# A change to a kernel

A Trainium2 kernel in raw Bass. Each change is traced through the code before it is run; then its result is given, and at the end why.

## The inputs

From the reference program:

~~~python
D_MODEL = 1024
BATCH = 1
SEQ = 512
DEPTH = 1
SSM_HEADS = 16
SSM_HEAD_DIM = 64
SSM_D_INNER = SSM_HEADS * SSM_HEAD_DIM
SSM_GROUPS = 2
SSM_STATE = 128
SSM_CONV_DIM = SSM_D_INNER + 2 * SSM_GROUPS * SSM_STATE
GDN_HEADS = 8
GDN_HEAD_K = 128
GDN_HEAD_V = 128
GDN_K_DIM = GDN_HEADS * GDN_HEAD_K
GDN_V_DIM = GDN_HEADS * GDN_HEAD_V
GDN_QKV_DIM = 2 * GDN_K_DIM + GDN_V_DIM
CONV_K = 4
CHUNK = 64
FFN_HIDDEN = -(-8 * D_MODEL // (3 * 256)) * 256
EPS = 1e-6
IN_SPLIT_SIZES = (SSM_D_INNER, SSM_CONV_DIM, SSM_HEADS,
                  GDN_QKV_DIM, GDN_V_DIM, GDN_HEADS, GDN_HEADS,
                  D_MODEL, D_MODEL)
IN_DIM = sum(IN_SPLIT_SIZES)
IN_SPLIT_IDX = tuple(int(i) for i in np.cumsum(IN_SPLIT_SIZES)[:-1])
_first_inputs = first_inputs
_narrow_inputs = first_inputs
HEAD_DIM = 64
RWKV_HEADS = 8
D_RWKV = RWKV_HEADS * HEAD_DIM
DECAY_LORA = 64
ICLR_LORA = 64
DECAY_SCALE = 0.606531
GN_EPS = 64e-5
ATT_HEADS = 8
D_ATT = ATT_HEADS * HEAD_DIM
def setup_inputs(seed=0):
    out = dict(first_inputs(seed))
    for name, value in second_inputs(seed + 1).items():
        if name != "x":
            out[name + "_2"] = value
    for name, value in third_inputs(seed + 2).items():
        if name != "x":
            out[name + "_3"] = value
    return out
def setup_inputs(seed=0):
    import zlib
    import numpy as np
    out = dict(_drawn_inputs(seed))
    spreads = {}
    factors = {'ssm_d': 3.338,
     'norm_w_2': 2.877,
     'w0_2': 3.382,
     'w_up_2': 3.684,
     'a0_2': 3.372,
     'a_up_2': 7.892,
     'k_k_2': 7.904,
     'r_k_2': 3.453,
     'gn_w_2': 6.388,
     'gn_b_2': 6.539,
     'q_gain_2': 8.0,
     'k_gain_2': 8.0,
     'w_b_out_2': 2.73,
     'ffn1_norm_3': 3.192,
     'mix_norm_3': 3.055,
     'a_ln_gain_3': 8.0,
     'a_ln_bias_3': 8.0,
     'a_b_s_3': 3.826,
     'b_q_norm_3': 6.55,
     'b_k_norm_3': 7.897,
     'b_lambda_q1_3': 64.0,
     'b_lambda_q2_3': 200.0,
     'b_lambda_k2_3': 8.0,
     'b_subln_3': 13.289,
     'ffn2_norm_3': 3.156}
    for name, (base, spread) in spreads.items():
        noise = np.random.default_rng([zlib.crc32(name.encode()), seed]).standard_normal(out[name].shape)
        drawn = base * np.exp(spread * noise) if base else spread * noise
        out[name] = __import__('jax').numpy.asarray(drawn.astype(out[name].dtype))
    for name, factor in factors.items():
        out[name] = (out[name] * factor).astype(out[name].dtype)
    return out
~~~

## The kernel

This version passes the check below. Parts that the changes do not touch are left out, as marked.

~~~python
import itertools
import math
from collections import namedtuple
import numpy as np
import concourse.bass as bass
from concourse import mybir
from contextlib import ExitStack
F32 = mybir.dt.float32
F32R = mybir.dt.float32r
I32 = mybir.dt.int32
ALU = mybir.AluOpType
ACT = mybir.ActivationFunctionType
AX = mybir.AxisListType
MUL, ADD, SUB, MAX, MIN = ALU.mult, ALU.add, ALU.subtract, ALU.max, ALU.min
NEG = -1.0e30
DECAY_SCALE = 0.606531
LAM_INIT = 0.8 - 0.6 * math.exp(-0.3 * 0)
# ... lines 18 to 49 left out
    at, n = {}, 0
    for k, v in c.items():
        at[k] = (n, n + v.shape[1])
# ... lines 53 to 75 left out
class Signal:
    def __init__(self, sem):
        self.sem, self.n, self.when, self.table = sem, 0, {}, None
    def begin(self):
        self.table, self.when, self.n = self.when if self.when else None, {}, 0
    def up(self, *event):
        self.n += 1
        if event:
            self.when[event] = self.n
        return self.sem, 1
    def now(self):
        return self.sem, self.n
    def at(self, *event):
        if self.table is None:
            return self.sem, 0
        return self.sem, self.table[event]
# ... lines 92 to 100 left out
    def wait_ge(self, sem, value):
        if value > self.had.get(id(sem), 0):
            self.had[id(sem)] = value
            if self.eng is not None:
                self.eng.wait_ge(sem, value)
# ... lines 106 to 111 left out
def v3(ap):
# ... lines 113 to 137 left out
IQ, IK, IX_RL, IX_X = (22, 23, 24, 25), 26, (27, 28), 29
RS0, RS1 = 30, 47
M2 = tuple(range(64, 72))
GG2 = (26, 27, 28, 29, RS0 + 9, RS0 + 10, RS0 + 11, RS0 + 12)
# ... lines 142 to 147 stand in the diff
G_LD, G_BS, G_WS, G_VT, G_T = (60, 61), 62, (63, 64), (65, 66, 67, 68), (69, 70, 71)
NB = (7, 7, 7, 6, 7, 7, 7)
# ... lines 150 to 156 stand in the diff
    q, k, v = QKV[h % 3]
    GS[h] = Head(*xyz, f"gw{h % 2}", q=q, k=k, v=v, dec=a[0], qe=a[1], kb=a[2], d=a[3], e=a[4], p=a[5], nb=f"nb{h % 2}")
    s = GS[h]
    INV["g", h] = Inversion(U=s.kb, L=s.q, d=s.d, e=s.e, p=s.p, bx=s.X, by=s.Y, bz=s.Z, levels=3)
for p in range(4):
    b, xyz = (RS0, RS1)[p % 2], ((2, 3, 4), (5, 6, 7))[p % 2]
    RP[p] = Duo(*xyz, f"gw{p % 2}", r=b, k=b + 1, v=b + 2, lw=b + 3, a=b + 4, c=b + 5, kk=b + 6, m=b + 7, W=b + 8,
                 sq=b + 16, mat=((b + 9, b + 9, b + 3, b + 5), (b + 10, b + 10, b + 8, b + 16)),
                 tok=(b + 13, b + 14, b + 15), inv=(b + 11, b + 12), z=b + 4, rs=b + 1, y=b + 2, g=b + 3, rr=b + 5,
                 w8=f"w8{p % 2}")
    for hh in range(2):
# ... lines 168 to 179 stand in the diff
             nb0=4, nb1=4, w80=8, w81=8, aw0=64, aw1=64, ac0=4, ac1=4)
SMALL.update({k: PAT[k][1] - PAT[k][0] for k in HALVES})
NORM_OF = dict.fromkeys(("s_z", "s_xbc", "small", "g_qkv", "g_z", "gate_s", "gate_g"), 0)
NORM_OF.update(ff_in=1, f1g=4, f1u=4, in3=5, f2g=6, f2u=6)
NORM_OF.update(dict.fromkeys(("pa", "qkv2", "gb", "iq", "ik", "iw", "gm"), 3))
TAG = dict(p_ssm="yssm", p_gdn="ygdn", w_out="m1", ff_dn="hid0", a_out="yr", b_out="yd", w_o="m2", f1d="hid1", a_proj="yg",
           b_proj="ydiff", b_proj2="ydiff2", out3="m3", f2d="hid2")
H0, H1 = tuple(range(0, 16, 2)), tuple(range(1, 16, 2))
PAIR = {
# ... lines 189 to 209 left out
def rm_bank(q, hh, i):
    return (q.X, q.Z)[hh] if i == 0 else ((q.X, q.Y), (q.Z, q.X), (q.Y, q.Z))[i - 1][hh]
SEG = {k: [[(x[0], float(x[1:])) for x in part.split("|")] for part in v.split()] for k, v in dict(
    dense="p1.36|s.25|g.58", sums="p.4 v1.0 s.4", xd="p.44 v.72", bt="p.44 s.6", cb="p.89 v.69", st0="v1.0", st="p.85 v1.3",
    ch="p.25 v.69", che="s1.75", cm="v.75|g1.2", sz="s.6 v.69", sy="p1.2 v1.6", sn1="s.62", sn1p="p.89", sn2="v2.7", sn2p="p.47", sn3="v.74",
    pair="s.63 v.77", hq="s1.23", hqp="p1.78", hn="v2.9", hnp="p.95", hn2="v1.4", hg="p.25 v1.4 s1.2", hb="p.25 v1.7",
    hu="p1.78 v1.4", i0="p.44 s.6 v1.7", il="p1.49 s.6|v.69", ip="p.89 v.69", it="p.44 s.6", iq="g1.3", im="p.89 v.69",
    in_="p1.43 v1.1", hk="p.87 v2.4", hs1="p.24 v.35", hs2="p.24 s.28", hs3="p.5 v.33", ho="s1.21", hop="p.89", hon="v2.7",
    hos="p.47", ho2="v1.43", hz="s.6 v.69", conv="s.6 v2.3", conv2="s.63 v.69", gate="s.6", branch="v1.05", part="v1.4", sh="s.6 v.74", wd="s.63",
    ru="p.53 s1.38", r1="v3.1 s.63", r1p="p.89", r2="v2.4", r2p="p.9", r3="v2.0", r3p="p.86", r3b="v1.3", r4="v4.3|s1.9",
    rm="p.95 v1.4", rt="p.44 s.6", rz="g.6", s1="p.45 s.27", s2="p.33 v.29", s4="p.45 v1.05", s3="p.55", ry1a="s.6",
# ... lines 221 to 227 stand in the diff
IDLE_ONLY = ("ixt",)
OPENERS = ("dense", "ixw", "ixs", "gvt", "gs")
def tiles(name, j, *after):
    return [("dense", name, j, c) for c in range(-(-WTS[name][1] // CH))] + list(after)
# ... lines 232 to 281 left out
def after(s, last):
    out = AFTER[s[0]](*s[1:]) if s[0] in AFTER else [last] if last else []
    if s[0] == "sa" and s[2] == "d" and s[1]:
        out = out + [("ixt", s[1], 15, 16)]
    return out
# ... lines 287 to 316 left out
def merge(chains, *fills):
    out, end, n = [], {}, [0] * len(fills)
    left = [list(c) for c in chains]
    now = dict(p=0.0, v=0.0, s=0.0, g=0.0)
    opened, freed = [0], {}
    last = {}
# ... lines 323 to 325 left out
    def put(s, when):
        if s[0] in OPENERS and (s[0] != "dense" or s[3] == 0):
            opened[0] += 1
            when = max(when, freed.get(opened[0] % 2, 0.0))
        for part in SEG.get(s[0], ()):
# ... lines 331 to 335 left out
            when = max(ends)
# ... lines 337 to 344 left out
    while any(a < len(f) for a, f in zip(n, fills)) or any(left):
# ... lines 346 to 361 left out
        if pick is not None and (inside is None or pick[5][0] not in OPENERS):
            _, when, _, i, u, s = pick
            for x in u if isinstance(u, list) else [u]:
                when = put(x, max(when, now["p"]) if x[0] == "dense" else when)
            left[i].remove(u)
            continue
        when = now["p"]
        while n[k] < len(fills[k]):
            when = put(fills[k][n[k]], when)
# ... lines 371 to 395 left out
def rwkv_pair(p):
# ... lines 397 to 402 left out
    return out + [("ry1a", p), ("ry1", p), ("ry2a", p), ("ry2", p), ("ry2n", p),
                  tiles("pa", 13 + p, ("sh", 13 + p, RP[p].g), ("rg", p)), ("ry3p", p), ("ry3", p), ("pair", "yr", p)]
def attention(u):
    return [("av",) + u, ("an1",) + u, ("an1p",) + u, ("an2",) + u, ("an2p",) + u, ("an3",) + u]
def dsa_job(f):
    u = ("d", f)
    out = attention(u)
    for qb in range(4):
        out += [("sa", qb) + u] + [(kind, m, qb) + u for kind in ("sb", "sc") for m in range(2)] + [("sd", qb) + u]
    return out + [("do_", f), ("pair", "yd", f)]
def diff_head(h):
    u = ("f", h)
# ... lines 415 to 421 stand in the diff
def residual(name, n):
    out = []
    norms = () if n is None else (2, 3) if n == 2 else (n,)
    for j in range(8):
        piece = tiles(name, j)
        out += piece[:-1] + ([("nsum", m, 6) for m in norms] if j == 7 else []) + piece[-1:] + [("res", name, j)]
        out += [("xg", n, j)] if n in (1, 4, 6) else []
        for m in norms:
            out += [("sq", m, j)] + ([("acc", m, j)] if 1 <= j <= 6 else [])
    return out + ([] if norms else [("store", j) for j in range(8)])
# ... lines 432 to 447 left out
def gated(name, gname, g0, x, m=None, gates=True):
    out = []
    for j in range(8):
        if gates:
            out += tiles(gname, g0 + j, ("gate", gname, g0 + j, x[j]))
        out += tiles(name, j, ("branch", name, j, gname, g0 + j, x[j], m and m[j]))
    return out
# ... lines 455 to 457 left out
def order():
    O = [("begin",), ("ada0",), ("halves",)]
# ... lines 460 to 462 left out
    def channel(g):
        out = []
        for F in range(4 * g, 4 * g + 4):
            after = [(k, F + 1, hh) for k in ("ch", "che") for hh in range(2)] if F % 4 < 3 else []
# ... lines 467 to 475 left out
    chain = [tiles("small", 0)] + [("sums", n) for n in range(5)]
# ... lines 477 to 506 left out
    O += [("pair", "m2", j) for j in range(8)] + wide(residual("w_o", 4))
    O += ffn(1, "f1d", 5)
    O += norm(5, [("load", "gmlp"), ("load", "diff")]) + [("rope", 0), ("rope", 1), ("lam",), ("gw",)]
    O += [s for j in range(4) for s in tiles("in3", 20 + j, ("gv", j), ("gvt", j))]
    mlp = [("gn", m) for m in range(4)] + [("gnn",)] + [("gn2", m) for m in range(4)]
    for f in range(4):
        mlp += [tiles("in3", 16 + f, ("gu", f)), ("gs", f), ("pair", "yg", f)]
    gates = [s for j in range(8) for s in tiles("in3", 8 + j, ("gate", "in3", 8 + j, GG3[j]))]
    rest = gated("a_proj", "in3", 0, M3) + gates
    rest += [s for j in range(8) for s in tiles("b_proj", j, ("part", "b_proj", j, "in3", 8 + j, GG3[j], M3[j]))]
# ... lines 517 to 524 stand in the diff
    return [("pool", tuple(range(7)))] + steps + [("pool", (0, 1))]
def order_of_panels(steps):
    panel = [(name, j, k0, min(k0 + 8, WTS[name][1])) for kind, name, j, c in (s for s in steps if s[0] == "dense")
             for k0 in (CH * c,) if k0 % 8 == 0]
# ... lines 529 to 541 left out
    bank, before, had, pool, n = {}, {}, {}, (0, 1), 0
# ... lines 543 to 574 left out
def build(nc, D, out):
    with ExitStack() as stack:
# ... lines 577 to 580 left out
        CN, PC, X = sbuf("CN", [128, NCN]), sbuf("PC", [128, NPC]), sbuf("X", [128, 8, 512])
        sm = sbuf("sm", [128, 576])
        W = [sbuf(f"W{i}", [128, 1024]) for i in range(NW)]
        R = [sbuf(f"R{i}", [128, 2048], F32R) for i in range(NH)]
        base = -(-nc.sbuf_base // 32) * 32
        sbuf("tiles", [128, NT * 512])
        tile = [nc.alloc_sbuf_tensor_at(f"t{i}", [128, 512], F32, offset=base + 2048 * i)[:, :] for i in range(NT)]
        rounded = [nc.alloc_sbuf_tensor_at(f"u{i}", [128, 512], F32R, offset=base + 2048 * i)[:, :] for i in range(NT)]
        bank = [stack.enter_context(nc.psum_tensor(f"bank{i}", [128, 512], F32))[:, :] for i in range(8)]
        small, n = {}, 0
# ... lines 591 to 594 left out
        parts = dict(nw=sr[:, 0:8], gw0=sr[:, 8:24], gw1=sr[:, 24:40])
        def t(i):
            return tile[i]
        def r(i):
            return rounded[i]
        def C(name):
            a, b = CAT[name]
            return CN[:, a:b]
        def P(name, j=0):
            return PC[:, PAT[name][0] + j:PAT[name][0] + j + 1]
# ... lines 605 to 613 left out
        s_l = {k: semaphore(f"s_load_{k}") for k in ("up", "gmlp", "diff")}
# ... lines 615 to 693 left out
        def tensor(e, w):
# ... lines 695 to 702 left out
            def dense(name, j, c):
# ... lines 704 to 707 left out
                for k in range(CH * c, min(CH * c + CH, KT)):
# ... lines 709 to 712 left out
                    hi, lo = operand(name, k)
# ... lines 714 to 722 left out
            def token_sum(b, x, n, first, last):
                one = C("blk")[:, 0:128:64] if n == 2 else C("ones")[:, 0:1]
                for m in range(4):
                    i = e.matmul(b[:, m * n:m * n + n], x[:, m * 128:m * 128 + 128], one, start=first and m == 0,
                                 stop=last and m == 3, skip_group_check=True)
                return i
            def spread(b, hi, lo):
                for m in range(4):
                    for part in (hi, lo):
                        i = e.matmul(b[:, m * 128:m * 128 + 128], part[:, m:m + 1].to_broadcast([128, 128]), CR[:, 0:128],
                                     start=part is hi, stop=part is lo)
                return i
# ... lines 735 to 965 left out
            def ixs(qb, h):
                W_ = 128 * (qb + 1)
# ... lines 968 to 1022 left out
            def s1(p, c):
                q = RP[p]
                tl, sc = c // 2, slice(c * 64, c * 64 + 64)
# ... lines 1026 to 1038 left out
            def s2(p, c):
                q = RP[p]
                sc = slice(c * 64, c * 64 + 64)
# ... lines 1042 to 1055 left out
            def s3(p, c):
                q = RP[p]
                tl, sc = c // 2, slice(c * 64, c * 64 + 64)
# ... lines 1059 to 1070 left out
            def ry1(p):
                q = RP[p]
                w.wait_ge(*RW.act.at("y", p))
                e.matmul(bank[q.X], C("blk"), t(q.y), start=True, stop=True).then_inc(*RW.pe.up("my", p))
            def ry2(p):
                q = RP[p]
                w.wait_ge(*RW.act.at("sqy", p))
                token_sum(bank[q.Y], t(q.sq), 2, True, True).then_inc(*RW.pe.up("ysum", p))
            def ry3p(p):
                q = RP[p]
                w.wait_ge(*RW.dve.at("nyy", p))
                spread2(bank[q.Z], small[q.nw][:, 16:24]).then_inc(*RW.pe.up("ry", p))
            def av(*u):
                q = AS[u]
                w.wait_ge(*AT.act.at("got", q.name, q.jv))
# ... lines 1086 to 1088 left out
            def an1p(*u):
# ... lines 1090 to 1094 left out
                token_sum(bank[q.X][:, 8:16], t(q.e[1]), 2, False, True).then_inc(*AT.pe.up("sum", u))
            def an2p(*u):
                q = AS[u]
                w.wait_ge(*AT.dve.at("ny", u))
                spread2(bank[q.X], small[q.nw][:, 32:40]).then_inc(*AT.pe.up("rq", u))
                spread2(bank[q.Y], small[q.nw][:, 40:48]).then_inc(*AT.pe.up("rk", u))
            def sa(qb, *u):
                q = AS[u]
                W_ = 128 * (qb + 1)
                w.wait_ge(*AT.dve.at("k", u))
                if qb:
                    w.wait_ge(*AT.act.at("et", u, 1 if u[0] == "d" else 0, qb - 1))
# ... lines 1107 to 1111 left out
            def sc(m, qb, *u):
# ... lines 1113 to 1117 left out
                i.then_inc(*AT.pe.up("et", u, m, qb))
            def sd(qb, *u):
                q = AS[u]
                heads = ((0, slice(0, 64)), (1, slice(64, 128))) if u[0] == "d" else ((0, slice(0, 128)),)
                w.wait_ge(*AT.act.at("et", u, heads[-1][0], qb))
# ... lines 1123 to 1127 left out
            def gvt(j):
                w.wait_ge(*GM.act.at("got", "in3", 20 + j))
                transpose4(opened("gvt", j), t(G_T[j % 3])).then_inc(*GM.pe.up("vt", j))
            def gs(f):
# ... lines 1132 to 1134 left out
                for m in range(4):
                    for hh in range(2):
                        g = 2 * f + hh
                        i = e.matmul(b[64 * hh:64 * hh + 64, m * 128:m * 128 + 128], t(G_VT[m])[:, g * 64:g * 64 + 64],
                                     v3(t(G_WS[g // 4]))[:, g % 4, :], start=True, stop=True)
                i.then_inc(*GM.pe.up("sp", f))
            def fr(h):
                q = AS["f", h]
                w.wait_ge(*AT.dve.at("q", ("f", h)))
                e.matmul(bank[q.X], C("rot"), t(q.q), start=True, stop=True).then_inc(*DF.pe.up("rot", h, 0))
                w.wait_ge(*AT.dve.at("kn", ("f", h)))
# ... lines 1146 to 1160 stand in the diff
        def vector(e, w):
            def newton(g, x, xc, y, v, mult=1.0):
                big = 3.4028234e38
                w.wait_ge(*g.now())
                e.tensor_scalar(xc, x, big, None, MIN).then_inc(*g.up())
                w.wait_ge(*g.now())
                e.tensor_scalar(y.bitcast(I32), xc.bitcast(I32), 1, None, ALU.logical_shift_right).then_inc(*g.up())
                w.wait_ge(*g.now())
                e.tensor_scalar(y.bitcast(I32), y.bitcast(I32), -1, 0x5F3759DF, MUL, ADD).then_inc(*g.up())
                for _ in range(3):
                    w.wait_ge(*g.now())
                    e.tensor_tensor(v, y, xc, MUL).then_inc(*g.up())
                    w.wait_ge(*g.now())
                    e.scalar_tensor_tensor(out=v, in0=v, scalar=-0.5, in1=y, op0=MUL, op1=MUL).then_inc(*g.up())
                    w.wait_ge(*g.now())
                    e.scalar_tensor_tensor(out=y, in0=v, scalar=1.5, in1=y, op0=ADD, op1=MUL).then_inc(*g.up())
                w.wait_ge(*g.now())
                e.scalar_tensor_tensor(out=y, in0=x, scalar=big, in1=y, op0=ALU.is_le, op1=MUL).then_inc(*g.up())
# ... lines 1179 to 1185 stand in the diff
                w.wait_ge(*g.now())
                e.tensor_scalar(y.bitcast(I32), xc.bitcast(I32), 1, None, ALU.logical_shift_right).then_inc(*g.up())
                w.wait_ge(*g.now())
                e.tensor_scalar(y.bitcast(I32), y.bitcast(I32), -1, 0x5F3759DF, MUL, ADD).then_inc(*g.up())
                for i in range(3):
                    w.wait_ge(*g.now())
                    e.tensor_tensor(v, y, xc, MUL).then_inc(*g.up())
                    w.wait_ge(*g.now())
                    e.scalar_tensor_tensor(out=v, in0=v, scalar=-0.5, in1=y, op0=MUL, op1=MUL).then_inc(*g.up())
# ... lines 1195 to 1201 stand in the diff
                w.wait_ge(*g.now())
                e.scalar_tensor_tensor(out=hi, in0=v, scalar=1.5, in1=xc, op0=ADD, op1=MUL).then_inc(*g.up())
                e.scalar_tensor_tensor(out=y, in0=v, scalar=1.5, in1=xc, op0=ADD, op1=MUL).then_inc(*g.up())
                w.wait_ge(*g.now())
                e.tensor_tensor(lo, y, hi.bitcast(F32), SUB).then_inc(*g.up())
            def acc(n, k):
                w.wait_ge(*NM.act.at("sq", n, k))
# ... lines 1209 to 1212 left out
            def rms2():
                q = small["gw0"]
                hi, lo = parts["gw0"][:, 0:8], parts["gw0"][:, 8:16]
                w.wait_ge(*NM.pe.at("sum", 2, 7))
# ... lines 1217 to 1219 left out
                w.wait_ge(*NM.pe.at("sum", 3, 7))
# ... lines 1221 to 1225 left out
            def rms(n):
                q = small["nw"]
                w.wait_ge(*NM.pe.at("sum", n, 7))
# ... lines 1229 to 1231 left out
            def h(n, k):
                if k < 8:
# ... lines 1234 to 1236 left out
                    if k >= 3:
                        w.wait_ge(*NM.act.at("hi", n, k - 3))
                        w.wait_ge(*(NM.dve if k % 2 or n == 3 else NM.pool).at("lo", n, k - 3))
                    e.scalar_tensor_tensor(out=t(SQ[k % 3]), in0=X[:, k, :], scalar=gain(n, k), in1=bank[NB[n]], op0=MUL,
                                           op1=MUL).then_inc(*NM.dve.up("h", n, k))
                if k and (k % 2 or n == 3):
                    w.wait_ge(*NM.act.at("hi", n, k - 1))
                    if n == 3:
                        e.scalar_tensor_tensor(out=r(2 * k - 1), in0=t(SQ[(k - 1) % 3]), scalar=small["mod"][:, k - 1:k],
                                               in1=r(2 * k - 2).bitcast(F32), op0=ADD, op1=SUB).then_inc(*NM.dve.up("lo", n, k - 1))
                    else:
                        e.tensor_tensor(r(2 * k - 1), t(SQ[(k - 1) % 3]), r(2 * k - 2).bitcast(F32),
                                        SUB).then_inc(*NM.dve.up("lo", n, k - 1))
            def xg(n, k):
                w.wait_ge(*NM.act.at("hi", n, k))
                e.scalar_tensor_tensor(out=r(2 * k + 1), in0=X[:, k, :], scalar=gain(n, k), in1=r(2 * k).bitcast(F32), op0=MUL,
                                       op1=SUB).then_inc(*NM.dve.up("lo", n, k))
# ... lines 1254 to 1257 left out
            def pair(tag, k):
                src, hi, lo = PAIR[tag]
                w.wait_ge(*PR.act.at("hi", tag, k))
                e.tensor_tensor(r(lo[k]), t(src[k]), r(hi[k]).bitcast(F32), SUB).then_inc(*PR.dve.up("lo", tag, k))
            def ffg(f, j):
                name, j0 = FFN[f][0], FFN[f][1]
                w.wait_ge(*PN.pe.at("dense", name, j0 + j))
                w.wait_ge(*NM.act.at("rb", FFN[f][4]))
                if j >= 4:
                    w.wait_ge(*PR.dve.at("lo", f"hid{f}", j - 4))
# ... lines 1268 to 1280 left out
            def res(name, j):
                scale = small["hm"][:, j:j + 1] if name == "w_o" else None if name == "ff_dn" else 0.5
# ... lines 1283 to 1307 left out
            def sums(n):
# ... lines 1309 to 1311 left out
                def after(i, *name):
                    i.then_inc(*SU.dve.up(*name))
                    w.wait_ge(*SU.dve.now())
# ... lines 1315 to 1454 left out
            def hn(h):
# ... lines 1456 to 1461 left out
                hi, lo = parts[q.nw][:, 0:8], parts[q.nw][:, 8:16]
# ... lines 1463 to 1553 left out
            def part(name, j, gname, gj, x, m):
# ... lines 1555 to 1562 left out
                e.tensor_tensor(t(m), t(m), s, ADD).then_inc(*BR.dve.up("part", name, j))
            def branch(name, j, gname, gj, x, m):
# ... lines 1565 to 1617 left out
            def ixs(qb, h):
                W_ = 128 * (qb + 1)
# ... lines 1620 to 1629 left out
            def ixt(qb, r0, r1):
                W_ = 128 * (qb + 1)
# ... lines 1632 to 1662 left out
            def r3(p):
                q = RP[p]
                m, k, a, r_ = (t(x) for x in (q.m, q.k, q.a, q.r))
# ... lines 1666 to 1678 left out
            def r4(p):
                q = RP[p]
                kk, m, k, a, r_, c, lw, W_ = (t(x) for x in (q.kk, q.m, q.k, q.a, q.r, q.c, q.lw, q.W))
# ... lines 1682 to 1703 left out
            def s2(p, c):
# ... lines 1705 to 1769 left out
            def sa(qb, *u):
                q = AS[u]
                W_ = 128 * (qb + 1)
# ... lines 1773 to 1782 left out
            def sb(m, qb, *u):
                q = AS[u]
                W_ = 128 * (qb + 1)
# ... lines 1786 to 1799 left out
                    e.tensor_scalar(c[:, 3:4], c[:, 3:4], small["lam"][:, 2:3], None, MUL).then_inc(*AT.dve.up())
# ... lines 1801 to 1815 left out
            def gw():
# ... lines 1817 to 1828 left out
            def gnn():
# ... lines 1830 to 1834 left out
            def gn2(m):
# ... lines 1836 to 1841 left out
            def gs(f):
# ... lines 1843 to 1851 left out
            def rope(n):
# ... lines 1853 to 1856 left out
                big = 12582912.0
                def after(i, *name):
                    i.then_inc(*DF.dve.up(*name))
                    w.wait_ge(*DF.dve.now())
# ... lines 1861 to 1872 left out
                after(e.tensor_scalar(o, o, 3.1415925, -3.1415925, MIN, MAX), "rope", n)
            def lam():
# ... lines 1875 to 1884 left out
                e.tensor_scalar(c[:, 2:3], c[:, 2:3], LAM_INIT, None, SUB).then_inc(*DF.dve.up("lam"))
            def fr(h):
                q = AS["f", h]
                for n, x, b, tmp in ((0, q.q, q.X, q.e[0]), (1, q.k, q.Y, q.e[1])):
                    w.wait_ge(*DF.pe.at("rot", h, n))
                    w.wait_ge(*DF.act.at("rope", 1))
                    w.wait_ge(*AT.pe.at("sum", ("f", h)))
                    e.tensor_tensor(t(tmp), bank[b], t(ROPE_S), MUL).then_inc(*DF.dve.up())
                    e.tensor_tensor(t(x), t(x), t(ROPE_C), MUL).then_inc(*DF.dve.up())
                    w.wait_ge(*DF.dve.now())
                    i = e.tensor_tensor(t(x), t(x), t(tmp), ADD)
                    if n:
# ... lines 1897 to 1935 stand in the diff
        def scalar(e, w):
            def split(q):
                key = RPANELS[q]
# ... lines 1939 to 1943 left out
                e.activation(R[q % NH][:, 0:n], W[p % NW][:, 0:n], ACT.Copy).then_inc(*PN.act.up("hi", key))
            def sq(n, k):
                w.wait_ge(*x_ready(n, k))
                if n == 0:
                    if k >= 3:
                        w.wait_ge(*NM.pe.at("sum", n, k - 3))
                    e.activation(t(SQ[k % 3]), X[:, k, :], ACT.Square).then_inc(*NM.act.up("sq", n, k))
                else:
                    if k >= 3:
                        w.wait_ge(*NM.dve.at("acc", n, k - 2))
                    e.activation(t(SA[n][1 + k % 2 if k else 0]), X[:, k, :], ACT.Square,
                                 scale=P("final_norm_w", k) if n == 3 else 1.0).then_inc(*NM.act.up("sq", n, k))
            def h(n, k):
                if k < 8:
                    w.wait_ge(*NM.dve.at("h", n, k))
                    if n == 3:
                        e.activation(r(2 * k), t(SQ[k % 3]), ACT.Identity,
                                     bias=small["mod"][:, k:k + 1]).then_inc(*NM.act.up("hi", n, k))
                    else:
                        e.activation(r(2 * k), t(SQ[k % 3]), ACT.Copy).then_inc(*NM.act.up("hi", n, k))
            def rb(n):
                w.wait_ge(*NM.pe.at("r", n))
                e.activation(t(RB), bank[NB[n]], ACT.Copy).then_inc(*NM.act.up("rb", n))
            def xg(n, k):
                w.wait_ge(*x_ready(n, k))
                e.activation(r(2 * k), X[:, k, :], ACT.Copy, scale=gain(n, k)).then_inc(*NM.act.up("hi", n, k))
            def pair(tag, k):
                src, hi, lo = PAIR[tag]
                for x in ready(tag, k):
                    w.wait_ge(*x)
                e.activation(r(hi[k]), t(src[k]), ACT.Copy).then_inc(*PR.act.up("hi", tag, k))
            def ffg(f, j):
# ... lines 1976 to 1979 left out
                e.activation(t(FT[j % 2]), t(FS[j % 4]), ACT.Tanh, scale=0.5).then_inc(*FF.act.up("t", f, j))
# ... lines 1981 to 1994 left out
            def sums(n):
# ... lines 1996 to 2003 left out
                if n == 1:
                    w.wait_ge(*SU.dve.at("z"))
                    e.activation(t(SUMS[2])[:, 96:128].rearrange("p (t c) -> p t c", t=4),
                                 bank[4][:, 0:256].rearrange("p (t c) -> p t c", t=4)[:, :, 32:40], ACT.Tanh,
                                 scale=0.5).then_inc(*SU.act.up("beta"))
# ... lines 2009 to 2102 left out
            def ixs(qb, h):
                W_ = 128 * (qb + 1)
# ... lines 2105 to 2108 left out
                e.activation(t(IX_RL[n % 2])[:, 0:W_], bank[BANK["ixs", qb * 8 + h]][:, 0:W_], ACT.Relu,
                             scale=0.125).then_inc(*IX.act.up("got", "ixs", qb * 8 + h))
# ... lines 2111 to 2145 left out
            def s1(p, c):
# ... lines 2147 to 2163 left out
            def ax(*u):
                q = AS[u]
                w.wait_ge(*PN.pe.at("dense", q.name, q.jv))
                for x in att_room(u):
                    w.wait_ge(*x)
                e.activation(t(q.v), bank[BANK[q.name, q.jv]], ACT.Copy).then_inc(*AT.act.up("got", q.name, q.jv))
# ... lines 2170 to 2180 left out
            def an1(*u):
                q = AS[u]
                w.wait_ge(*AT.act.at("got", q.name, q.jk))
                for x in att_slot(u):
                    w.wait_ge(*x)
                e.activation(t(q.e[0]), t(q.q), ACT.Square).then_inc(*AT.act.up("sqq", u))
                e.activation(t(q.e[1]), t(q.k), ACT.Square).then_inc(*AT.act.up("sqk", u))
            def sa(qb, *u):
                q = AS[u]
                W_ = 128 * (qb + 1)
# ... lines 2191 to 2195 left out
            def sc(m, qb, *u):
                q = AS[u]
                W_ = 128 * (qb + 1)
                w.wait_ge(*AT.pe.at("et", u, m, qb))
                if qb:
                    w.wait_ge(*AT.pe.at("pv", u, qb - 1))
                e.activation(t(q.et[m])[:, 0:W_], bank[(q.X, q.Y)[m]][:, 0:W_], ACT.Copy).then_inc(*AT.act.up("et", u, m, qb))
            def dg(f):
# ... lines 2204 to 2207 left out
                if f >= 2:
                    w.wait_ge(*PR.dve.at("lo", "yd", f - 2))
                e.activation(t(q.o), bank[BANK["gb", f]], ACT.Tanh, scale=0.5).then_inc(*AT.act.up("gb", f))
            def gv(j):
# ... lines 2212 to 2215 left out
            def gvt(j):
# ... lines 2217 to 2222 left out
            def gn(m):
# ... lines 2224 to 2228 left out
                e.activation(sq_, x, ACT.Square, accum_out=c).then_inc(*GM.act.up("var", m))
            def gu(f):
                w.wait_ge(*PN.pe.at("dense", "in3", 16 + f))
                if f >= 2:
                    w.wait_ge(*PR.dve.at("lo", "yg", f - 2))
                w.wait_ge(*GM.act.at("var", 3))
                e.activation(t(G_T[f % 2]), bank[BANK["in3", 16 + f]], ACT.Gelu).then_inc(*GM.act.up("got", "in3", 16 + f))
            def rope(n):
                o = t((ROPE_C, ROPE_S)[n])
                w.wait_ge(*DF.dve.at("rope", n))
                e.activation(o, o, ACT.Sin).then_inc(*DF.act.up("rope", n))
            def lam():
                c = small["lam"]
                w.wait_ge(*DF.dve.at("l0"))
                e.activation(c[:, 0:2], c[:, 0:2], ACT.Exp).then_inc(*DF.act.up("l"))
# ... lines 2244 to 2265 stand in the diff
        def gpsimd(e, w):
            def split(q):
                key = RPANELS[q]
                p = PLACE[key]
                n = (key[3] - key[2]) * WTS[key[0]][2]
                w.wait_ge(*PN.act.at("hi", key))
                e.tensor_tensor(R[q % NH][:, 1024:1024 + n], W[p % NW][:, 0:n], R[q % NH][:, 0:n].bitcast(F32),
                                SUB).then_inc(*PN.pool.up("lo", key))
            def h(n, k):
                if n != 3 and k and k % 2 == 0:
                    w.wait_ge(*NM.act.at("hi", n, k - 1))
                    e.tensor_tensor(r(2 * k - 1), t(SQ[(k - 1) % 3]), r(2 * k - 2).bitcast(F32),
                                    SUB).then_inc(*NM.pool.up("lo", n, k - 1))
# ... lines 2279 to 2290 left out
            def iq(n, *v):
                V_ = INV[v]
                w.wait_ge(*(IV.pe.at("y", v, n - 1) if n else IV.pe.at("sq", v, 2)))
                e.tensor_tensor(v3(t(V_.d)), v3(t(V_.L)), C(f"q{16 << n}").unsqueeze(1).broadcast_to([128, 4, 128]),
                                MUL).then_inc(*IV.pool.up("q", v, n))
            def branch(name, j, gname, gj, x, m):
                if name == "b_proj2":
                    w.wait_ge(*BR.dve.at("part", "b_proj", j))
# ... lines 2299 to 2314 left out
        def sync(e, w):
            sent = [0]
            def fetch(upto):
                while sent[0] < min(upto, len(PANELS)):
                    p = sent[0]
                    name, j, k0, k1 = PANELS[p]
                    if p >= NW:
# ... lines 2322 to 2324 left out
                        else:
                            w.wait_ge(*PN.pool.at("lo", before))
# ... lines 2327 to 2388 left out
def col(v):
    return v.reshape(-1, 128).T
def layout(I):
# ... lines 2392 to 2394 left out
    part = [w[:, o[i]:o[i + 1]] for i in range(9)]
# ... lines 2396 to 2425 left out
    up = np.zeros((128, 2, 512), np.float32)
# ... lines 2427 to 2434 left out
    P = {
# ... lines 2436 to 2463 left out
~~~

## The check

Each version is built for the chip and then run in the instruction-level simulator with its race detector on. The run must end, and the outputs must be finite and agree with the reference within bounds. A version can fail by a data race, a semaphore race, a deadlock, NaN or inf, wrong values, a read of memory that it has not written, or a refusal by the build. The simulator fills memory that was never written with NaN and refuses most reads of bytes that still belong to an earlier tile.

## Change 1, to the kernel above

~~~diff
--- before.py
+++ after.py
@@ -142,6 +142,7 @@
 ROPE_C, ROPE_S = 16, 17
 M3 = tuple(range(18, 26))
 GG3 = tuple(range(26, 34))
+LIMIT = 2.0 ** 64 * (1 - 2.0 ** -22)
 PT = (66, 67)
 YD = tuple(range(34, 42))
 F_PI, F_AN, F_N, F_LAM = 34, 35, 36, 37
@@ -150,7 +151,7 @@
 Head = namedtuple("Head", "X Y Z nw nb q k v dec qe kb d e p")
 Inversion = namedtuple("Inversion", "U L d e p bx by bz levels")
 Duo = namedtuple("Duo", "X Y Z nw w8 r k v lw a c kk m W sq mat tok inv z rs y g rr")
-Attention = namedtuple("Attention", "X Y Z nw col name jv jq jk gains v q k e et o")
+Attention = namedtuple("Attention", "X Y Z nw parts col name jv jq jk gains v q k e et o")
 GS, RP, AS, INV = {}, {}, {}, {}
 for h in range(8):
     a, xyz = ((41, 42, 43, 44, 45, 51), (53, 54, 55, 56, 57, 58))[h % 2], ((2, 3, 4), (5, 6, 7))[h % 2]
@@ -168,12 +169,12 @@
         INV["r", p, hh] = Inversion(U=b + 9 + hh, L=b + (3, 13)[hh], d=b + (5, 14)[hh], e=b + (8, 15)[hh], p=b + 11 + hh, bx=xyz[0], by=xyz[1],
                                bz=xyz[2], levels=2)
     v, q, k = ((b, b + 1, b + 2), (b, b + 1, b + 2), (22, 23, 24), (RS0 + 8, RS1 + 8, 25))[p]
-    AS["d", p] = Attention(*xyz, f"aw{p % 2}", v=v, q=q, k=k, e=(b + 3, b + 4), et=(b + 5, b + 6), o=b + 7, col=f"ac{p % 2}",
+    AS["d", p] = Attention(*xyz, f"aw{p % 2}", f"gw{p % 2}", v=v, q=q, k=k, e=(b + 3, b + 4), et=(b + 5, b + 6), o=b + 7, col=f"ac{p % 2}",
                       name="qkv2", jv=8 + p, jq=p, jk=4 + p, gains=("q_gain", "k_gain"))
 for h in range(8):
     v, q, k = ((42, 43, 44), (45, 46, 47), (60, 61, 62), (63, 64, 65))[h % 4]
     b, xyz = (48, 52)[h % 2], ((2, 3, 4), (5, 6, 7))[h % 2]
-    AS["f", h] = Attention(*xyz, f"aw{h % 2}", v=v, q=q, k=k, e=(b, b + 1), et=(b + 2, b + 3), o=None, col=f"ac{h % 2}", name="in3",
+    AS["f", h] = Attention(*xyz, f"aw{h % 2}", f"gw{h % 2}", v=v, q=q, k=k, e=(b, b + 1), et=(b + 2, b + 3), o=None, col=f"ac{h % 2}", name="in3",
                       jv=40 + h, jq=24 + h, jk=32 + h, gains=("b_q_norm", "b_k_norm"))
 HALVES = ("ssm_conv_w", "ssm_conv_b", "gdn_conv_w", "w0", "a0", "k_a")
 SMALL = dict(nw=16, cs=8, mod=24, gc=8, hm=8, omu=17, al=24, iw=32, mx=8, lam=4, gm=24, gw0=32, gw1=32,
@@ -221,7 +222,7 @@
     ry1="p.86 v.69", ry2a="s.61", ry2="p.89", ry2n="v2.4", ry3p="p.9", ry3="v2.9", rg="s.63", ixp="s.6", ixw="p.25 v.2",
     ixs="p.6 s.49 v.59", ixt="v1.4", ax="s.6", ap="s.6", av="p.44 s.6", an1="s1.24", an1p="p1.78", an2="v3.3", an2p="p1.8",
     an3="v1.48", sa="p.6 v1.46 s1.1", sb="v1.06", sc="p.27 s.44", sd="p.6", dg="s.6 v.69", do_="v.69", fr="p1.7 v4.7",
-    ft1="s.6 v1.5", ft1s="s1.2", ft1p="p1.7", ft2="v6.5", ft2r="s.63", ft3="v1.44", gv="s.6", gu="s.6", gvt="p.44 s1.13",
+    ft1="s1.2", ft1p="p.9", ft2="v4.1", ft2r="s.63", ft3="v1.44", fc1="p.9", fc2="v3.0", fc3="p.9", fc4="v.74", gv="s.6", gu="s.6", gvt="p.44 s1.13",
     gn="v1.33 s.81", gnn="v2.4", gn2="v1.4", gs="p.88 v1.38").items()}
 HOP, SLACK, AHEAD_IN_CHAIN = 0.2, 0.3, 6
 EVACUATE = ("conv", "sz", "hz", "gate", "branch", "part", "sh", "ax", "ap", "dg", "gv", "gu", "ixp", "ixw", "ixs", "gvt", "gs")
@@ -415,7 +416,7 @@
     out = attention(u) + [("fr", h)]
     for qb in range(4):
         out += [("sa", qb) + u, ("sb", 0, qb) + u, ("sc", 0, qb) + u, ("sd", qb) + u]
-    return out + [("ft1", h), ("ft1s", h), ("ft1p", h), ("ft2", h), ("ft2r", h), ("ft3", h)]
+    return out + [("ft1", h)] + [(k, h) for k in (("ft1p", "ft2", "ft2r", "ft3") if h < 6 else ("fc1", "fc2", "fc3", "fc4"))]
 def norm(n, head=()):
     first = [("nsum", 2, 7), ("nsum", 3, 7), ("rms2",)] if n == 3 else [("nsum", n, 7)] * (n > 0) + [("rms", n)]
     return first + [("rmsp", n)] + list(head) + [("h", n, k) for k in range(9)]
@@ -517,8 +518,8 @@
     O += merge([[s for h in range(a, 8, 2) for s in diff_head(h)] for a in range(2)] + [mlp, [("pair", "ydiff", h) for h in range(6)]],
                sum([attention_in(("f", h)) for h in range(8)], []), rest)
     O += [("pair", "ydiff2", h) for h in range(2)]
-    O += wide(gated("b_proj2", "in3", 8, GG3, M3, False))
-    O += [("pair", "m3", j) for j in range(8)] + wide(residual("out3", 6))
+    last = [tiles("b_proj2", j, ("branch", "b_proj2", j, "in3", 8 + j, GG3[j], M3[j])) + [("pair", "m3", j - 2)] * (j > 1) for j in range(8)]
+    O += wide(sum(last, []) + [("pair", "m3", 6), ("pair", "m3", 7)] + residual("out3", 6))
     O += ffn(2, "f2d", None)
     return O
 def wide(steps):
@@ -1146,15 +1147,21 @@
                 e.matmul(bank[q.Y], C("rot"), t(q.k), start=True, stop=True).then_inc(*DF.pe.up("rot", h, 1))
             def ft1p(h):
                 q = AS["f", h]
-                w.wait_ge(*DF.act.at("oc", h))
-                e.matmul(bank[q.X], C("ones"), t(q.et[0]), start=True, stop=True).then_inc(*DF.pe.up("oc", h))
-                w.wait_ge(*DF.act.at("od", h))
-                e.matmul(bank[q.Y], C("ones"), t(q.et[1]), start=True, stop=True).then_inc(*DF.pe.up("od", h))
+                w.wait_ge(*DF.act.at("sq", h))
+                e.matmul(bank[q.Y], C("ones"), t(q.e[0]), start=True, stop=True).then_inc(*DF.pe.up("sum", h))
+            def fc1(h):
+                q = AS["f", h]
+                w.wait_ge(*DF.act.at("sq", h))
+                token_sum(bank[q.Y], t(q.e[0]), 1, True, True).then_inc(*DF.pe.up("sum", h))
+            def fc3(h):
+                q = AS["f", h]
+                w.wait_ge(*DF.dve.at("r", h))
+                spread(bank[q.X], parts[q.parts][:, 0:4], parts[q.parts][:, 4:8]).then_inc(*DF.pe.up("rb", h))
             do = dict(dense=dense, nsum=nsum, rmsp=rmsp, scaled=scaled, sums=sums, xd=xd, bt=bt, cb=cb, st=st, ch=ch, sy=sy,
                       sn1p=sn1p, sn2p=sn2p, i0=i0, il=il, ip=ip, it=it, im=im, in_=in_, hqp=hqp, hnp=hnp, hg=hg, hb=hb,
                       hu=hu, hk=hk, hs1=hs1, hs2=hs2, hs3=hs3, hop=hop, hos=hos, ada2=ada2, ixw=ixw, ixs=ixs, ru=ru, r1p=r1p,
                       r2p=r2p, r3p=r3p, rm=rm, rt=rt, s1=s1, s2=s2, s4=s4, s3=s3, ry1=ry1, ry2=ry2, ry3p=ry3p, av=av,
-                      an1p=an1p, an2p=an2p, sa=sa, sc=sc, sd=sd, gvt=gvt, gs=gs, fr=fr, ft1p=ft1p)
+                      an1p=an1p, an2p=an2p, sa=sa, sc=sc, sd=sd, gvt=gvt, gs=gs, fr=fr, ft1p=ft1p, fc1=fc1, fc3=fc3)
             for kind, *a in ORDER:
                 if kind in do:
                     do[kind](*a)
@@ -1179,7 +1186,7 @@
                 if mult != 1.0:
                     w.wait_ge(*g.now())
                     e.tensor_scalar(y, y, mult, None, MUL).then_inc(*g.up())
-            def newton_parts(g, x, xc, y, v, hi, lo, part=None):
+            def newton_parts(g, x, xc, y, v, hi, lo, part=None, limit=None):
                 big = 3.4028234e38
                 w.wait_ge(*g.now())
                 e.tensor_scalar(xc, x, big, None, MIN).then_inc(*g.up())
@@ -1195,7 +1202,10 @@
                     if i < 2:
                         w.wait_ge(*g.now())
                         e.scalar_tensor_tensor(out=y, in0=v, scalar=1.5, in1=y, op0=ADD, op1=MUL).then_inc(*g.up())
-                e.scalar_tensor_tensor(out=xc, in0=x, scalar=big, in1=y, op0=ALU.is_le, op1=MUL).then_inc(*g.up())
+                if limit:
+                    e.scalar_tensor_tensor(out=xc, in0=limit[0], scalar=limit[1], in1=y, op0=ALU.is_lt, op1=MUL).then_inc(*g.up())
+                else:
+                    e.scalar_tensor_tensor(out=xc, in0=x, scalar=big, in1=y, op0=ALU.is_le, op1=MUL).then_inc(*g.up())
                 if part:
                     w.wait_ge(*g.now())
                     e.tensor_scalar(part[0], part[0], part[1], None, MUL).then_inc(*g.up())
@@ -1897,39 +1907,43 @@
                         i.then_inc(*AT.dve.up("k", ("f", h)))
                     else:
                         i.then_inc(*AT.dve.up())
-            def ft1(h):
+            def ft2(h):
+                q = AS["f", h]
+                w.wait_ge(*DF.pe.at("sum", h))
+                e.tensor_scalar(t(q.q), bank[q.Y], 1.0 / 128, 1e-6 * 2.0 ** -64, MUL, ADD).then_inc(*DF.dve.up())
+                w.wait_ge(*DF.dve.now())
+                e.reciprocal(t(q.q), t(q.q)).then_inc(*DF.dve.up("rec", h))
+            def ft3(h):
+                q = AS["f", h]
+                r_, o = t(q.q), t(YD[h])
+                w.wait_ge(*DF.act.at("r", h))
+                e.scalar_tensor_tensor(out=r_, in0=bank[q.Y], scalar=LIMIT, in1=r_, op0=ALU.is_lt, op1=MUL).then_inc(*DF.dve.up())
+                w.wait_ge(*DF.dve.now())
+                e.scalar_tensor_tensor(out=o, in0=r_, scalar=P("subln"), in1=o, op0=MUL, op1=MUL).then_inc(*DF.dve.up("y", h))
+            def fc2(h):
+                q = AS["f", h]
+                n = small[q.nw]
+                s2 = (1.0 - LAM_INIT) ** 2 * 2.0 ** -64
+                w.wait_ge(*DF.pe.at("sum", h))
+                e.tensor_copy(n[:, 0:4], bank[q.Y][:, 0:4]).then_inc(*DF.dve.up())
+                e.tensor_scalar(n[:, 4:8], bank[q.Y][:, 0:4], 1.0 / 128, 1e-6 * 2.0 ** -64, MUL, ADD).then_inc(*DF.dve.up())
+                w.wait_ge(*DF.dve.now())
+                newton_parts(DF.dve, n[:, 4:8], n[:, 8:12], n[:, 12:16], n[:, 16:20], parts[q.parts][:, 0:4],
+                             parts[q.parts][:, 4:8], (n[:, 8:12], s2 ** 0.5), (n[:, 0:4], LIMIT))
+                DF.dve.when["r", h] = DF.dve.n
+            def fc4(h):
                 q = AS["f", h]
                 o = t(YD[h])
+                w.wait_ge(*DF.pe.at("rb", h))
                 w.wait_ge(*DF.act.at("o", h))
-                e.tensor_scalar(t(q.e[0]), o, 1e18, -1e18, MIN, MAX).then_inc(*DF.dve.up("oc", h))
-                e.tensor_scalar(t(q.e[1]), o, 2.0 ** -70, None, MUL).then_inc(*DF.dve.up("od", h))
-            def ft2(h):
-                q = AS["f", h]
-                oc, od, r_ = t(q.e[0]), t(q.e[1]), t(q.q)
-                def after(i, *name):
-                    i.then_inc(*DF.dve.up(*name))
-                    w.wait_ge(*DF.dve.now())
-                w.wait_ge(*DF.pe.at("od", h))
-                after(e.tensor_scalar(oc, bank[q.Y], 2.0 ** -12, None, ALU.is_lt))
-                after(e.tensor_scalar(od, bank[q.Y], 2.0 ** -12 * (1 - 2.0 ** -22), 2.0 ** 70, MIN, MUL))
-                after(e.tensor_scalar(od, od, 2.0 ** 70, None, MUL))
-                after(e.tensor_tensor(od, od, bank[q.X], MAX))
-                after(e.tensor_scalar(r_, od, 1.0 / 128, 1e-6, MUL, ADD))
-                after(e.reciprocal(r_, r_), "rec", h)
-            def ft3(h):
-                q = AS["f", h]
-                oc, r_, o = t(q.e[0]), t(q.q), t(YD[h])
-                w.wait_ge(*DF.act.at("r", h))
-                e.tensor_tensor(r_, r_, oc, MUL).then_inc(*DF.dve.up())
-                w.wait_ge(*DF.dve.now())
-                e.scalar_tensor_tensor(out=o, in0=r_, scalar=P("subln"), in1=o, op0=MUL, op1=MUL).then_inc(*DF.dve.up("y", h))
+                e.scalar_tensor_tensor(out=o, in0=o, scalar=P("subln"), in1=bank[q.X], op0=MUL, op1=MUL).then_inc(*DF.dve.up("y", h))
             do = dict(acc=acc, rms2=rms2, rms=rms, h=h, xg=xg, xscale=xscale, pair=pair, ffg=ffg, ffs=ffs, ffu=ffu, res=res,
                       conv=conv, conv2=conv2, sums=sums, xd=xd, st0=st0, st=st, ch=ch, cb=cb, cm=cm, sz=sz, sy=sy, sn2=sn2,
                       sn3=sn3, i0=i0, il=il, ip=ip, im=im, in_=in_, hn=hn, hn2=hn2, hg=hg, hb=hb, hu=hu, hk=hk, hs1=hs1,
                       hs3=hs3, hon=hon, ho2=ho2, hz=hz, part=part, branch=branch, ada0=ada0, ada=ada, ada3=ada3,
                       halves=halves, ixw=ixw, ixs=ixs, ixt=ixt, sh=sh, r1=r1, r2=r2, r3=r3, r3b=r3b, r4=r4, rm=rm, s2=s2,
                       s4=s4, ry1=ry1, ry2n=ry2n, ry3=ry3, an2=an2, an3=an3, sa=sa, sb=sb, dg=dg, do_=do_, gw=gw, gn=gn,
-                      gnn=gnn, gn2=gn2, gs=gs, rope=rope, lam=lam, fr=fr, ft1=ft1, ft2=ft2, ft3=ft3)
+                      gnn=gnn, gn2=gn2, gs=gs, rope=rope, lam=lam, fr=fr, ft2=ft2, ft3=ft3, fc2=fc2, fc4=fc4)
             for kind, *a in ORDER:
                 if kind in do:
                     do[kind](*a)
@@ -2244,22 +2258,17 @@
             def ft1(h):
                 q = AS["f", h]
                 w.wait_ge(*AT.pe.at("pv", ("f", h), 3))
+                e.activation(t(q.e[0]), bank[q.Z], ACT.Square, scale=2.0 ** -32).then_inc(*DF.act.up("sq", h))
                 e.activation(t(YD[h]), bank[q.Z], ACT.Copy).then_inc(*DF.act.up("o", h))
-            def ft1s(h):
-                q = AS["f", h]
-                w.wait_ge(*DF.dve.at("oc", h))
-                e.activation(t(q.et[0]), t(q.e[0]), ACT.Square).then_inc(*DF.act.up("oc", h))
-                w.wait_ge(*DF.dve.at("od", h))
-                e.activation(t(q.et[1]), t(q.e[1]), ACT.Square).then_inc(*DF.act.up("od", h))
             def ft2r(h):
                 q = AS["f", h]
                 w.wait_ge(*DF.dve.at("rec", h))
-                e.activation(t(q.q), t(q.q), ACT.Sqrt, scale=(1.0 - LAM_INIT) ** 2).then_inc(*DF.act.up("r", h))
+                e.activation(t(q.q), t(q.q), ACT.Sqrt, scale=(1.0 - LAM_INIT) ** 2 * 2.0 ** -64).then_inc(*DF.act.up("r", h))
             do = dict(split=split, sq=sq, h=h, rb=rb, xg=xg, pair=pair, ffg=ffg, conv=conv, conv2=conv2, sums=sums, bt=bt,
                       che=che, sz=sz, sn1=sn1, i0=i0, il=il, it=it, hq=hq, hg=hg, hs2=hs2, ho=ho, hz=hz, gate=gate,
                       ada0=ada0, ixp=ixp, ixs=ixs, sh=sh, wd=wd, ru=ru, r1=r1, r4=r4, rt=rt, s1=s1, ry1a=ry1a, ry2a=ry2a,
                       rg=rg, ax=ax, av=av, ap=ap, an1=an1, sa=sa, sc=sc, dg=dg, gv=gv, gvt=gvt, gn=gn, gu=gu, rope=rope,
-                      lam=lam, ft1=ft1, ft1s=ft1s, ft2r=ft2r)
+                      lam=lam, ft1=ft1, ft2r=ft2r)
             for kind, *a in ORDER:
                 if kind in do:
                     do[kind](*a)
~~~

### Trace

1. The hunks, in diff order.
- `LIMIT = 2.0 ** 64 * (1 - 2.0 ** -22)` is a new constant.
- `Attention` gains `parts` after `nw`; both constructors pass `gw0` or `gw1`.
- `SEG` costs: `ft1s` goes, `fc1` to `fc4` come.
- `diff_head`: heads 0-5 end in `ft1, ft1p, ft2, ft2r, ft3`; heads 6, 7 end in `ft1, fc1, fc2, fc3, fc4`.
- `order`: `pair m3` steps are interleaved with `b_proj2`, under one `wide`.
- Tensor: `ft1p` does one matmul to bank Y; `fc1` does a token sum to Y; `fc3` spreads to X.
- Vector: `newton_parts` takes `limit`; `ft1` goes; `ft2`, `ft3` are rewritten; `fc2`, `fc4` are added.
- Scalar: `ft1` squares bank Z into `e[0]`, then copies Z to `YD[h]`; `ft1s` goes; the `ft2r` scale gains 2^-64.

2. Names. Field order is X Y Z nw parts, and `*xyz, "aw..", "gw.."` fills it. `parts` has `gw0=sr[:, 8:24]` and `gw1=sr[:, 24:40]`, 16 columns each, and 0:4 and 4:8 are used. `aw0=64` leaves room for `n[:, 0:20]`. Every printed wait on the removed `oc` and `od` events disappears with its block. The new DF events `sq`, `sum`, `rb` and `r` are recorded; `DF.dve.when["r", h]` uses the key `("r", h)`, the tuple that `at("r", h)` looks up. The dispatch lists gain `fc1`, `fc3` on PE and `fc2`, `fc4` on DVE.

3. Arithmetic, heads 0-5. The square is (2^-32 o)^2, so Y holds S·2^-64. `ft2` forms 2^-64(S/128 + 1e-6) and takes the reciprocal; Sqrt with scale 0.64·2^-64 gives 0.8/sqrt(S/128 + 1e-6). The smallest argument is about 5.4e-26 and its reciprocal about 1.8e25, both normal fp32. The old mask tested S·2^-140 < 2^-12, meaning S < 2^128. The new one tests S·2^-64 below 2^64(1 - 2^-22): the same threshold apart from a rounding margin.

4. Does the missing clamp give inf? Squaring overflows only for |o| above about 2^96. Such a token has S above 2^128 and is zeroed by either version. The printed `lam` is an exponential whose inputs are partly scaled by 200 and 8, but their base sizes are not printed. Nothing printed puts o near 2^96, so this remains a small doubt.

5. Arithmetic, heads 6 and 7. `token_sum(..., 1, ...)` puts sums of 128 tokens into columns 0..3 of Y. Only m=0 starts, so its clear leaves the bits of columns 1-3 clear, and those writes overwrite, as the Trainium skill's PSUM page states. `fc2` copies the sums to `n[:, 0:4]` and the scaled mean to 4:8, then waits. In `newton_parts`, after i=2 the masked `xc` write reads `limit[0]`, long complete, and `y`, settled before i=2's first wait. `xc`'s last reader, `tensor_tensor(v, y, xc)`, was waited on before the second `v` operation. `part[0]` is that same `xc`, 8:12, multiplied by 0.8·2^-32 after a wait. Since rsqrt of the scaled mean is 2^32 times the wanted value, the scale is right. `hi`, `y` and `lo` follow with waits, and `r` marks the last. `spread` multiplies a broadcast column by the identity, so X[i, j] is the factor of token j, and `fc4` applies `subln` and o.

6. Operands. `ft3` and `fc4` each take one PSUM tensor and one SBUF tensor; `ft2` and `fc2` take one PSUM input. ACT reads PSUM and writes SBUF fp32. All are legal, and all start at partition 0.

7. `e[0]` inside a head. Its earlier DVE users in `fr` precede the `k` signal, on which PE's `sa` waits, before `pv` 3, on which `ft1` waits. PE reads it only after `sq`. Closed by `w.wait_ge(*AT.pe.at("pv", ("f", h), 3))`.

8. Banks inside a head. Y's score readers finish before `pv` 3; X is read last by ACT's `sc`, which feeds `pv`. PE writes Y after `sq` and X after `r`, so both are ordered. Between `sq` and `o`, PE touches only Y and X of this head, not Z.

9. Can head h+2 overwrite a bank too early? `ft1p` used to wait on `oc`, which followed the Z copy; `sq` precedes that copy. PE could then reach `av(h+2)` while ACT still copies Z, and `ft3` now reads Y late. Lines 1086-1088 of `av` are left out, so its bank and further waits are not visible.

10. Evidence on that gap: before the change `ft3` read `q.e[0]` on DVE, and `an1(h+2)` overwrites `e[0]` on ACT, whose only printed order behind head h was `rec`, earlier than `ft3`. The waits from `att_slot(u)` in `an1` therefore had to cover `ft3`'s end for that code to be free of a race. Whether `av` uses the same list is unseen. For `an2p`, which writes X and Y, the wait on `ny` comes from a DVE step behind `ft3(h)` in DVE's program order, so `ft3`'s read of Y precedes it.

11. `e[0]` across heads: `ft1p(h)` reads it on PE. ACT passes `ft2r(h)`, which waits on `rec`, which follows `sum`, before `an1(h+2)`. Closed.

12. `YD[h]`: `ft3` waits on `r`, a later count than `o` on the same ACT semaphore; `fc4` waits on `o` explicitly.

13. End of the merge. The wide pool reuses banks 2-6. Does a `b_proj2` matmul reach X of head 6 or 7 before `fc4` has read it? Its operands come from `pair ydiff2`, whose DVE part stands after both `fc4` steps in program order, and DVE is strict FIFO. The `lo` signal follows both reads.

14. Interleaving. At j=2 the `pair m3 0` step follows `branch` 2 and needs only branch 0; at j=7 it is pair 5; 6 and 7 come before `out3`. No matmul of `b_proj2` needs an m3 pair, so no cycle forms. Would m3's hi/lo tiles overlap `ydiff2`'s, which later `b_proj2` matmuls still read? The `PAIR` table (lines 189-209) is left out, so the printed lines show no overlap and no proof of disjointness. M3 column j-2 is finished by then, and GG3 is not written by the pair's visible lines.

15. Weighing. No printed line fails. The riskiest access is `ft3`'s late read of bank Y together with the Z copy after `sq`; step 10's evidence that `an1` must cover `ft3`'s end supports it, and `ny` closes the Y write of `an2p`. The remaining doubts are the m3 pair tiles, then `av`'s unseen waits, either of which would surface as a data race. The forecast is a pass.

Verdict before the run: it passes the check (chance of passing: 80 in 100).

### Result

The version produced NaN or inf.

~~~text
NonfiniteError: dt.float32@bank4_set:[[512, 128], [1, 512]]_acted has 65536 nonfinite elements, 100%
~~~

## Trying a fix

The message counts all 65536 elements of `bank4` as nonfinite after an activation. Bank 4 is Z of the even heads, and `ft1` newly runs `ACT.Square` on it with `scale=2.0 ** -32`. That square is inf once |o| passes 2^96. Step 4 saw this limit but judged it remote. The message fits it: `lam` is an exponential of inputs enlarged by 64, 200 and 8, so o is likely that large. The removed clamp at 1e18 had prevented it. A repair must bound o before squaring yet keep the mask: a clamp at 2^65 gives a square of 2^66, above `LIMIT`, and alters no token with S below 2^128. A smaller scale alone would lose the epsilon. `fc4` has a sibling slip: o times `subln` may overflow before the masking zero.

~~~diff
--- before.py
+++ after.py
@@ -223,5 +223,5 @@
     ixs="p.6 s.49 v.59", ixt="v1.4", ax="s.6", ap="s.6", av="p.44 s.6", an1="s1.24", an1p="p1.78", an2="v3.3", an2p="p1.8",
     an3="v1.48", sa="p.6 v1.46 s1.1", sb="v1.06", sc="p.27 s.44", sd="p.6", dg="s.6 v.69", do_="v.69", fr="p1.7 v4.7",
-    ft1="s1.2", ft1p="p.9", ft2="v4.1", ft2r="s.63", ft3="v1.44", fc1="p.9", fc2="v3.0", fc3="p.9", fc4="v.74", gv="s.6", gu="s.6", gvt="p.44 s1.13",
+    ft1="s.6 v.75", ft1s="s.6", ft1p="p.9", ft2="v4.1", ft2r="s.63", ft3="v1.44", fc1="p.9", fc2="v3.0", fc3="p.9", fc4="v.74", gv="s.6", gu="s.6", gvt="p.44 s1.13",
     gn="v1.33 s.81", gnn="v2.4", gn2="v1.4", gs="p.88 v1.38").items()}
 HOP, SLACK, AHEAD_IN_CHAIN = 0.2, 0.3, 6
@@ -417,5 +417,5 @@
     for qb in range(4):
         out += [("sa", qb) + u, ("sb", 0, qb) + u, ("sc", 0, qb) + u, ("sd", qb) + u]
-    return out + [("ft1", h)] + [(k, h) for k in (("ft1p", "ft2", "ft2r", "ft3") if h < 6 else ("fc1", "fc2", "fc3", "fc4"))]
+    return out + [("ft1", h), ("ft1s", h)] + [(k, h) for k in (("ft1p", "ft2", "ft2r", "ft3") if h < 6 else ("fc1", "fc2", "fc3", "fc4"))]
 def norm(n, head=()):
     first = [("nsum", 2, 7), ("nsum", 3, 7), ("rms2",)] if n == 3 else [("nsum", n, 7)] * (n > 0) + [("rms", n)]
@@ -1908,4 +1908,8 @@
                     else:
                         i.then_inc(*AT.dve.up())
+            def ft1(h):
+                q = AS["f", h]
+                w.wait_ge(*DF.act.at("o", h))
+                e.tensor_scalar(t(q.e[0]), t(YD[h]), 2.0 ** 65, -2.0 ** 65, MIN, MAX).then_inc(*DF.dve.up("oc", h))
             def ft2(h):
                 q = AS["f", h]
@@ -1937,5 +1941,5 @@
                 w.wait_ge(*DF.pe.at("rb", h))
                 w.wait_ge(*DF.act.at("o", h))
-                e.scalar_tensor_tensor(out=o, in0=o, scalar=P("subln"), in1=bank[q.X], op0=MUL, op1=MUL).then_inc(*DF.dve.up("y", h))
+                e.scalar_tensor_tensor(out=o, in0=bank[q.X], scalar=P("subln"), in1=o, op0=MUL, op1=MUL).then_inc(*DF.dve.up("y", h))
             do = dict(acc=acc, rms2=rms2, rms=rms, h=h, xg=xg, xscale=xscale, pair=pair, ffg=ffg, ffs=ffs, ffu=ffu, res=res,
                       conv=conv, conv2=conv2, sums=sums, xd=xd, st0=st0, st=st, ch=ch, cb=cb, cm=cm, sz=sz, sy=sy, sn2=sn2,
@@ -1944,5 +1948,5 @@
                       halves=halves, ixw=ixw, ixs=ixs, ixt=ixt, sh=sh, r1=r1, r2=r2, r3=r3, r3b=r3b, r4=r4, rm=rm, s2=s2,
                       s4=s4, ry1=ry1, ry2n=ry2n, ry3=ry3, an2=an2, an3=an3, sa=sa, sb=sb, dg=dg, do_=do_, gw=gw, gn=gn,
-                      gnn=gnn, gn2=gn2, gs=gs, rope=rope, lam=lam, fr=fr, ft2=ft2, ft3=ft3, fc2=fc2, fc4=fc4)
+                      gnn=gnn, gn2=gn2, gs=gs, rope=rope, lam=lam, fr=fr, ft1=ft1, ft2=ft2, ft3=ft3, fc2=fc2, fc4=fc4)
             for kind, *a in ORDER:
                 if kind in do:
@@ -2259,6 +2263,9 @@
                 q = AS["f", h]
                 w.wait_ge(*AT.pe.at("pv", ("f", h), 3))
-                e.activation(t(q.e[0]), bank[q.Z], ACT.Square, scale=2.0 ** -32).then_inc(*DF.act.up("sq", h))
                 e.activation(t(YD[h]), bank[q.Z], ACT.Copy).then_inc(*DF.act.up("o", h))
+            def ft1s(h):
+                q = AS["f", h]
+                w.wait_ge(*DF.dve.at("oc", h))
+                e.activation(t(q.e[0]), t(q.e[0]), ACT.Square, scale=2.0 ** -32).then_inc(*DF.act.up("sq", h))
             def ft2r(h):
                 q = AS["f", h]
@@ -2269,5 +2276,5 @@
                       ada0=ada0, ixp=ixp, ixs=ixs, sh=sh, wd=wd, ru=ru, r1=r1, r4=r4, rt=rt, s1=s1, ry1a=ry1a, ry2a=ry2a,
                       rg=rg, ax=ax, av=av, ap=ap, an1=an1, sa=sa, sc=sc, dg=dg, gv=gv, gvt=gvt, gn=gn, gu=gu, rope=rope,
-                      lam=lam, ft1=ft1, ft2r=ft2r)
+                      lam=lam, ft1=ft1, ft1s=ft1s, ft2r=ft2r)
             for kind, *a in ORDER:
                 if kind in do:
~~~

Each square is at most 2^66 and a token's sum at most 2^73, so everything stays finite; a token holding an element of 2^64 or more is still masked. `sq` now follows `o`, so PE goes on only after the copy of Z. The clamp writes `e[0]` where the passing version did. Left over are the late read of bank Y in `ft3` and the m3 tiles in the unseen `PAIR`, which the NaN may have hidden. A pass is likelier. Chance of passing: 78 in 100.

The patched version passed the check.

The pass confirms the overflow and the clamp; the patched version was not run on a chip. It cures the fault and keeps the single sum. It gives up the square taken straight from bank Z: a vector clamp and a second wait on the scalar engine return in every head. The reordered product in `fc4` was not tested alone, so its need is not proven. The source of the large values in `lam` stays a guess.

## Why change 1 failed

The check's rule decides: no inf on the way, even where a later mask makes it 0. The ScalarE skill page gives func(scale * in + bias), so the scale acts before the square. Before the change, `1e18, -1e18, MIN, MAX` and `2.0 ** -70` bounded every square. Harm on a chip is unclear: reciprocal (in heads 6 and 7 the `MIN` clamp) and mask would turn inf into 0, if the fp32 matmul keeps it.

The trace in hindsight. Step 4 reached the line and its threshold, then let it go: "Nothing printed puts o near 2^96, so this remains a small doubt." It also reasoned that such a token "is zeroed by either version". That holds for the final product only, and in heads 6 and 7 not even there if o times `subln` overflows in the `fc4` of change 1, since inf times 0 is NaN; here the check rejects the inf in the result of the `ACT.Square` itself, before the mask.

The printed code gave warning. The removed pair, the `1e18` clamp and the `2.0 ** -70` scale, kept squares finite over the whole fp32 range, and the input factors 64 and 200 feed an exponential. The base sizes are not printed, so certainty was out of reach, but a lost guard with such inputs deserved first rank. Step 15 does not even list it, and its "No printed line fails" is false of the square in scalar `ft1`.

Step 9's early release of bank Z, with `sq` ahead of the copy, is gone in the patched version: `sq` follows `oc`, which follows `o`. The late read of Y in `ft3` stays there and passes, as do the interleaved m3 pairs of step 14.

To carry over. When a change replaces a clamp before a square by a scale factor, compute the input size at which the scaled square overflows, and treat inf on the way as a failure even if a later mask would zero it.
